# Transformer layer: windowed attention, pooling mixer and product-key expert feed-forward

A Trainium2 kernel in Tile, and a series of changes to it. Each change is traced through the code, then its result is given.

The kernel takes 512 tokens in four blocks of 128 through attention and pooling, then through a feed-forward over 16384 experts selected by product keys. Block 0 fetches its experts' rows by indirect DMA into the five `row` slots. For blocks 1 to 3, `u_part` computes all activations in 128 steps: block 1's go to `late`, while those of blocks 2 and 3 stay in on-chip tiles or go to `ahead`. The gates of blocks 2 and 3 are scattered with accumulation into `gate`, and `dense` multiplies them with the activations and runs the result against `v_experts` on the tensor engine. Semaphores and slot releases are generated from the recorded accesses; manual dependencies order the scatters head by head.

## The inputs

The reference program's inputs, by name, type and shape:

~~~text
x: float32 [1, 512, 1024]
ln_mix_g: float32 [1, 1024]
w_in: float32 [1, 1024, 3840]
b_in: float32 [1, 3840]
attn_sinks: float32 [1, 16]
w_attn_up: float32 [1, 1024, 1024]
w_pool_grp: float32 [1, 4, 128, 128]
pool_scale: float32 [1, 512]
w_pool_up: float32 [1, 512, 1024]
w_o: float32 [1, 1024, 1024]
ln_ffn_g: float32 [1, 1024]
w_query: float32 [1, 1024, 2048]
sub_keys: float32 [1, 8, 2, 128, 128]
u_experts: float32 [1, 16384, 1024]
v_experts: float32 [1, 16384, 1024]
ln_final_g: float32 [1024]
~~~

## The kernel

This version passes the check below. Parts that the changes do not touch are left out, as marked.

~~~python
from contextlib import ExitStack
import numpy as np
import concourse.bass as bass
import concourse.bacc as bacc
import concourse.tile as tile
from concourse import mybir
from concourse.bass_types import dram_disjoint_views
from concourse.bass_utils import run_bass_kernel_spmd
from concourse.masks import make_identity
F32 = mybir.dt.float32
F32R = mybir.dt.float32r
I32 = mybir.dt.int32
U32 = mybir.dt.uint32
AF = mybir.ActivationFunctionType
ALU = mybir.AluOpType
AX = mybir.AxisListType
P = 128
D = 1024
KD = D // P
SEQ = 512
NBLK = SEQ // P
TQ = 256
HEADS = 16
NEG = -1e30
WINDOWS = (2, 4, 8, 16)
PH = 8
TOPK = 16
NKEY = 128
SEGS = ((0, 1, 16, 0), (1, 1, 8, 16), (2, 1, 5, 24), (3, 1, 4, 29), (4, 1, 3, 33), (5, 3, 2, 36), (8, 8, 1, 42))
NCAND = 50
FEW = ((0, 1, 8, 0, 0), (1, 1, 4, 16, 8), (2, 1, 2, 24, 12), (3, 1, 2, 29, 14), (4, 1, 1, 33, 16), (5, 1, 1, 36, 17),
       (6, 1, 1, 38, 18), (7, 1, 1, 40, 19))
NFEW = 20
EPS = 1e-5
LOW = -3e38
GB = 0
LB = 1
VB = 2
NV = 2
TU = SEQ - P
NT = TU // P
TD = NV * P
NZ = 16
AJ = 4
NI = 4
R_A = 3.8
LAG = 8
T_Z, T_A, T_O, T_W, T_S = 7.0, 0.5, 2.0, 1.2, 0.0
BEHIND = 3
HP = 400
R_S = 1.5
U_S = 4
LOOK = 2
KEEP = 4
HELD = (64, 60)
SC = 1.4
RAW, ROWS, WB = 3, 5, 3
class Layer:
    def __init__(self, ctx, tc, a):
        self.ctx, self.tc, self.nc, self.a = ctx, tc, tc.nc, a
        nc = self.nc
        self.c = self.pool("const", 1)
        self.s = self.pool("small", 2)
        self.w = self.pool("wstream", 2)
        self.rows = self.pool("rows", ROWS, side="right", reuse_waits="tile")
        self.work, self.owed = [], 0.0
        self.xs = ExitStack()
        self.x = self.xs.enter_context(tc.tile_pool(name="xpair", bufs=1, side="right"))
        c = self.c
        self.ident = c.tile([P, P], F32, name="ident")
        make_identity(nc, self.ident)
        self.eps = c.tile([P, 1], F32, name="eps")
        nc.vector.memset(self.eps, EPS)
        nc.scalar.activation(self.s.tile([P, 1], F32, name="sd"), self.eps, AF.Sqrt)
        self.hg = c.tile([P, D], F32, name="hg")
        self.natg = c.tile([P, D], F32, name="natg")
        self.svg = c.tile([P, 16, TOPK], F32, name="svg")
        self.sig = c.tile([P, 16, TOPK], U32, name="sig")
        self.eig = c.tile([P, P], I32, name="eig")
        self.gwg = c.tile([P, P], F32, name="gwg")
        self.hspill = nc.dram_tensor("hspill", (NBLK - 1, P, D), F32, kind="Internal").ap()
        self.ahead = nc.dram_tensor("ahead", (NKEY, P, TD), F32, kind="Internal").ap()
        self.late = nc.dram_tensor("late", (NKEY * P * P, 1), F32, kind="Internal").ap()
        self.gate = nc.dram_tensor("gate", (NKEY * P * TD, 1), F32, kind="Internal").ap()
        self.parts = dram_disjoint_views(self.gate, NV * TOPK)
    def consts(self):
        a = self.a
        self.pscale = self.const("pscale", a["pool_scale"], [P, 4])
        self.wgrp = self.const("wgrp", a["w_pool_grp"], [P, 4, P])
        self.icnt = self.const("icnt", a["icnt"].partition_broadcast(P), [P, 4, 16])
        self.fewpos = self.const("fewpos", a["fewpos"].partition_broadcast(P), [P, NFEW])
        self.iota = self.const("iota", a["iota"].partition_broadcast(P), [P, P])
        self.tok = self.c.tile([P, NV], I32, name="tok")
        self.nc.sync.dma_start(out=self.tok, in_=a["tok"])
    def pool(self, name, bufs, **kw):
        return self.ctx.enter_context(self.tc.tile_pool(name=name, bufs=bufs, **kw))
    def const(self, name, src, shape):
        t = self.c.tile(shape, F32, name=name)
        self.nc.sync.dma_start(out=t, in_=src)
        return t
    def split(self, src, hi, lo):
        self.nc.scalar.copy(hi, src)
        self.low(src, hi, lo)
    def mm3(self, out, l, r, first, last):
        mm = self.nc.tensor.matmul
        mm(out, lhsT=l[0], rhs=r[0], start=first, stop=False)
        mm(out, lhsT=l[0], rhs=r[1], start=False, stop=False)
        mm(out, lhsT=l[1], rhs=r[0], start=False, stop=last)
    def low(self, src, hi, lo):
        self.lowered = self.nc.vector.tensor_tensor(lo, src, hi.bitcast(F32), op=ALU.subtract).ins
    def weights(self, src, late=False):
        raw, hi, lo = (self.w.tile([P, D], t, name="w" + n, tag="w" + n, bufs=b)
                       for n, t, b in (("r", F32, RAW), ("h", F32R, WB), ("l", F32R, WB)))
        self.nc.sync.dma_start(out=raw, in_=src)
        self.nc.scalar.copy(hi, raw)
        if not late:
            self.low(raw, hi, lo)
            return hi, lo
        return (hi, lo), lambda: self.low(raw, hi, lo)
    def plan(self, keys):
        self.keys, self.ready = list(keys), []
    def fetch(self, name, i, look=LOOK):
        while self.keys and len(self.ready) <= look:
            n, j = self.keys.pop(0)
            self.ready.append(((n, j), self.weights(self.a[n][j])))
        key, w = self.ready.pop(0)
        assert key == (name, i)
        return w
    def norm(self, x, g, out):
        nc = self.nc
        ss = self.s.tile([P, 1], F32, name="ss")
        nc.scalar.activation(out, x, AF.Square, accum_out=ss)
        sd = self.s.tile([P, 1], F32, name="sd")
        nc.scalar.activation(sd, ss, AF.Sqrt, bias=self.eps, scale=1.0 / D)
        r = self.s.tile([P, 1], F32, name="r")
        nc.vector.reciprocal(r, sd)
        nc.vector.scalar_tensor_tensor(out, x, r, g, op0=ALU.mult, op1=ALU.mult)
    def transpose_split(self, x, n, hi, lo):
        nc = self.nc
        ps = self.big([P, n, P], "tr")
        for k in range(n):
            nc.tensor.transpose(ps[:, k, :], x[:, k * P:(k + 1) * P], self.ident)
        self.split(ps, hi, lo)
    def pair(self, pool, tag, nt=TU):
        return tuple(pool.tile([P, KD, nt], F32R, name=tag + n, tag=tag + n, bufs=1) for n in "hl")
    def psum(self, ctx, name, nbig):
        self.ps = ctx.enter_context(self.tc.tile_pool(name=name, bufs=1, space=bass.MemoryType.PSUM))
        self.nbig, self.nmm = nbig, 8 - 2 * nbig
    def big(self, shape, name):
        return self.ps.tile(shape, F32, name=name, tag="big", bufs=self.nbig)
    def mm_tile(self, n):
        return self.ps.tile([P, n], F32, name="mm", tag="mm", bufs=self.nmm)
    def project(self, w, x, sl, nk=KD):
        ps = self.mm_tile(sl.stop - sl.start)
        for k in range(nk):
            c = slice(k * P, (k + 1) * P)
            self.mm3(ps, (w[0][:, c], w[1][:, c]), (x[0][:, k, sl], x[1][:, k, sl]), k == 0, k == nk - 1)
        return ps
    def z_block(self, f, xn, dst):
        w = self.fetch("w_in", f)
        ps = self.mm_tile(TU)
        for k in range(KD):
            if k == KD // 2:
                yield 1
            c = slice(k * P, (k + 1) * P)
            self.mm3(ps, (w[0][:, c], w[1][:, c]), (xn[0][:, k, :], xn[1][:, k, :]), k == 0, k == KD - 1)
        self.nc.scalar.activation(dst, ps, AF.Identity, bias=self.b_in[:, f:f + 1])
    def zq(self, mp, qs, xn, f):
        if f % 2 == 0:
            qs[f // 2] = mp.tile([P, 2, TU], F32, name="q", tag="q", bufs=3)
        return self.z_block(f, xn, qs[f // 2][:, f % 2, :])
    def tick(self, amount):
        for w in self.work:
            if not w.done:
                with self.tc.issue_after(self.lowered):
                    w.spend(amount)
                return
    def lead(self, mp, t2, t4, kT, vn, carry, g, prologue, rest, others):
        nc, a = self.nc, self.a
        one = self.m.tile([P, 3, KD, P], F32, name="mh", tag="mh", bufs=1)
        two = self.m.tile([P, 24, P], F32, name="ml", tag="ml", bufs=1)
        xT, att, mT = one[:, 0], one[:, 1], one[:, 2]
        gates, qa = two[:, :16], two[:, 16:]
        yT = mp.tile([P, 4, P], F32, name="yh", tag="yh", bufs=1)
        def raw(src):
            w = self.rows.tile([P, D], F32, name="row", tag="row")
            nc.sync.dma_start(out=w, in_=src)
            return w
        def mm(ps, w, x, nk=KD):
            for k in range(nk):
                nc.tensor.matmul(ps, lhsT=w[:, k * P:(k + 1) * P], rhs=x[:, k, :], start=k == 0, stop=k == nk - 1)
        def z(f, dst, w=None):
            if w is None:
                w = raw(a["w_in"][f])
            ps = self.mm_tile(P)
            mm(ps, w, xT)
            self.copied = nc.scalar.activation(dst, ps, AF.Identity, bias=self.b_in[:, f:f + 1])
        def across(src):
            ps = self.big([P, KD, P], "tr")
            for k in range(KD):
                nc.tensor.transpose(ps[:, k, :], src[:, k * P:(k + 1) * P], self.ident)
            nc.scalar.copy(xT, ps)
        def attended(c, po):
            nc.scalar.copy(att[:, c, :], po)
        def pooled(j, y):
            nc.vector.tensor_copy(yT[:, j, :], y)
        first = raw(a["w_in"][8]), raw(a["w_in"][9])
        rest()
        self.norm(self.hg, g, self.natg)
        across(self.natg)
        kz, vT = t2()[:, :P], t2()[:, :P]
        z(8, kz, first[0])
        for kv in range(2):
            for half in range(2):
                nc.scalar.dma_start(out=kT[half * 64:half * 64 + 64, kv, :P], in_=kz[kv * 64:kv * 64 + 64, :])
        z(9, vT, first[1])
        tp = self.mm_tile(P)
        nc.tensor.transpose(tp, vT, self.ident)
        nc.vector.tensor_copy(vn[:, 0, :], tp)
        active = []
        def step():
            for u in list(active):
                if next(u, 0) == 0:
                    active.remove(u)
        for f in range(8):
            z(f, qa[:, f, :])
            step()
            if f % 2:
# ... lines 229 to 231 left out
                if f == 5:
                    with self.tc.issue_after(self.copied.ins):
                        others()
        for j in range(4):
# ... lines 236 to 243 left out
        while active:
            step()
        with self.tc.issue_after(self.exp.ins):
            nc.scalar.activation(gates, gates, AF.Sigmoid)
        g2 = t4()
# ... lines 249 to 272 left out
        subk = mp.tile([P, 16, P], F32, name="sk", tag="sk", bufs=1)
        with self.tc.issue_after(self.exp.ins):
            nc.sync.dma_start(out=subk, in_=a["sub_keys"])
        last = None
        def match(i, qT):
            if i % 4 == 0:
                self.pss = self.mm_tile(4 * P).rearrange("p (i k) -> p i k", i=4)
            nc.tensor.matmul(self.pss[:, i % 4, :], lhsT=qT, rhs=subk[:, i, :], start=True, stop=True)
            if i % 4 == 3:
                sc = t4()[:, :4 * P].rearrange("p (i k) -> p i k", i=4)
                nc.scalar.copy(sc, self.pss)
                r = range(4)
                self.top16([sc[:, j, :] for j in r], [self.svg[:, i - 3 + j, :] for j in r],
                           [self.sig[:, i - 3 + j, :] for j in r])
        for i in range(16):
# ... lines 288 to 291 left out
            nc.scalar.copy(qT, ps)
            if last is not None:
                match(i - 1, last)
            last = qT
        match(i, last)
    def mixing(self, mp, xn):
# ... lines 298 to 309 left out
        def t2():
            return mp.tile([P, TU + 16], F32, name="t2", tag="t2", bufs=7)
        def t4():
            return mp.tile([P, D], F32, name="t4", tag="t4", bufs=4)
        def prologue(j):
            b = j
            if j < NT:
                rows = slice(b * P, (b + 1) * P)
                self.norm(xin[:, b, :], g, nat[:, b, :])
                self.transpose_split(nat[:, b, :], KD, xn[0][:, :, rows], xn[1][:, :, rows])
        def attended(tq):
            return lambda c, po: self.split(po, att[0][:, c, tq], att[1][:, c, tq])
        def pooled(j, y):
            self.split(y, yp[0][:, j, :], yp[1][:, j, :])
        qs = {}
        g = t4()
        self.mask = mp.tile([P, 2 * P], F32, name="mask", bufs=1)
        kT = mp.tile([P, 2, SEQ], F32, name="kT", bufs=1)
        vn = mp.tile([P, NBLK, P], F32, name="vn", bufs=1)
        carry = mp.tile([P, 4, 16], F32, name="carry", bufs=1)
        xin = mp.tile([P, NT, D], F32, name="xin", tag="al")
        nat = mp.tile([P, NT, D], F32, name="xnat", tag="ah")
        nc.sync.dma_start(out=self.hg, in_=a["x"][0, :P, :])
        nc.scalar.dma_start(out=g, in_=a["ln_mix_g"][0].partition_broadcast(P))
        def rest():
            self.b_in = self.const("b_in", a["b_in"], [P, 30])
            self.sinks = self.const("sinks", a["attn_sinks"][0].partition_broadcast(P), [P, HEADS])
            nc.sync.dma_start(out=self.mask, in_=a["mask"])
        def others():
            self.consts()
            for b in range(NT):
                nc.sync.dma_start(out=xin[:, b, :], in_=a["x"][0, (b + 1) * P:(b + 2) * P, :])
        self.lead(mp, t2, t4, kT, vn, carry, g, prologue, rest, others)
        def room():
            t = mp.tile([P, 2048], F32, name="sk", tag="sk", bufs=1)
            at = 0
            def take(n, shape, dt=F32):
                nonlocal at
                size = int(np.prod(shape[1:]))
                v = t[:, at:at + size]
                at += size
                if dt != F32:
                    v = v.bitcast(dt)
                if len(shape) == 3:
                    v = v.rearrange("p (a b) -> p a b", a=shape[1])
                return v
            return take
        def eq(shape):
            v = t4()[:, :int(np.prod(shape[1:]))]
            return v.rearrange("p (a b c) -> p a b c", a=shape[1], b=shape[2])
        self.work = [Background(self.select(room(), eq, self.svg, self.sig, self.eig, self.gwg)),
                     Background(self.gather(self.natg, self.eig, self.gwg))]
        def run(*steps):
            for s in steps:
                for _ in s:
                    pass
# ... lines 366 to 382 left out
        yp = tuple(mp.tile([P, 4, TU], F32R, name="y" + n, tag="y" + n, bufs=1) for n in "hl")
        gates = {}
        def gate(f):
            gates[f] = t2()[:, :TU]
            return self.z_block(f, xn, gates[f])
# ... lines 388 to 420 left out
        for o in range(KD):
# ... lines 422 to 432 left out
            with self.tc.issue_after(self.exp.ins):
                nc.scalar.activation(ga, ga, AF.Sigmoid)
            pa = self.project(self.fetch("w_attn_up", o), att, full)
            nc.vector.tensor_tensor(ga, pa, ga, op=ALU.mult)
            nc.vector.tensor_tensor(ga, ga, gp, op=ALU.add)
# ... lines 438 to 444 left out
    def attention(self, t4, b, quad, q, tq, kT, vn, put):
        nc = self.nc
        k0 = 0 if b else P
        w = 2 * P - k0
        kv = quad // 2
# ... lines 450 to 455 left out
        def t(n):
            return self.s.tile([P, 2, 2], F32, name=n)
# ... lines 458 to 461 left out
        mx, ng, sk, den = t("mx"), t("ng"), t("sk"), t("den")
        nc.vector.reduce_max(mx.rearrange("p a b -> p (a b)"), sm[:, :, k0:], axis=AX.X)
        nc.vector.tensor_tensor(mx, mx, snk, op=ALU.max)
        nc.vector.tensor_scalar(ng, mx, -1.0, None, op0=ALU.mult)
        nc.vector.tensor_tensor(sk, snk, mx, op=ALU.subtract)
        nc.scalar.activation(sk, sk, AF.Exp)
# ... lines 468 to 488 left out
        put(slice(2 * quad, 2 * quad + 2), po)
    def pooling(self, t2, g, n, carry, first, put):
        nc = self.nc
        pz = t2()[:, :n + 16]
        if first:
            nc.vector.memset(pz[:, :16], 0.0)
        else:
            nc.vector.tensor_copy(pz[:, :16], carry[:, g, :])
        yield pz[:, 16:]
        if first:
            nc.vector.tensor_copy(carry[:, g, :], pz[:, n:])
        win = WINDOWS[g]
# ... lines 501 to 507 left out
        nc.vector.scalar_tensor_tensor(pl, prev[:, 16:], 1.0 / win, pz[:, 16:], op0=ALU.mult, op1=ALU.subtract)
        if first:
            nc.vector.tensor_tensor(pl[:, :16], prev[:, 16:32], self.icnt[:, g, :], op=ALU.mult)
            nc.vector.tensor_tensor(pl[:, :16], pl[:, :16], pz[:, 16:32], op=ALU.subtract)
# ... lines 512 to 517 left out
    def residual(self, wp, mg, xn2):
        nc = self.nc
        nat = {}
        g = wp.tile([P, D], F32, name="gf")
        nc.scalar.dma_start(out=g, in_=self.a["ln_ffn_g"][0].partition_broadcast(P))
        wo = {0: self.fetch("w_o", 0)}
        def load(k):
            raw = self.w.tile([P, D], F32, name="wr", tag="wr", bufs=RAW)
            nc.sync.dma_start(out=raw, in_=self.a["w_o"][k])
            wo[k] = [wp.tile([P, D], F32R, name=f"wo{z}{k}") for z in "hl"]
            self.split(raw, *wo[k])
        def project(blocks):
            ps = [self.big([P, 2, 512], "ho") for _ in blocks]
            for k in range(KD):
                if k not in wo:
                    load(k)
                self.tick(T_W)
                for j, b in enumerate(blocks):
                    sl = slice((b - 1) * P, b * P)
                    for n in range(2):
                        c = slice(n * 512, (n + 1) * 512)
                        self.mm3(ps[j][:, n, :], (mg[0][:, k, sl], mg[1][:, k, sl]),
                                 (wo[k][0][:, c], wo[k][1][:, c]), k == 0, k == KD - 1)
            for j, b in enumerate(blocks):
                hb = wp.tile([P, D], F32, name="hb", tag="hb", bufs=2)
                nc.sync.dma_start(out=hb, in_=self.a["x"][0, b * P:(b + 1) * P, :])
                nc.vector.tensor_tensor(hb, ps[j].rearrange("p a b -> p (a b)"), hb, op=ALU.add)
                nc.sync.dma_start(out=self.hspill[b - LB], in_=hb)
                nat[b] = wp.tile([P, D], F32, name="nat", tag="nat", bufs=2)
                self.norm(hb, g, nat[b])
        def spread(blocks):
            for b in blocks:
                rows = slice((b - 1) * P, b * P)
                self.transpose_split(nat[b], KD, xn2[0][:, :, rows], xn2[1][:, :, rows])
        project((1, 2))
        project((3,))
        spread((1, 2, 3))
    def scores(self, xn2, tp, sv, si, subk):
        nc = self.nc
# ... lines 557 to 561 left out
        def match(i, qT):
# ... lines 563 to 570 left out
            for j in range(NT):
                b = LB + j
                sc = tp.tile([P, 4, P], F32, name="sc", tag="sc", bufs=2)
                nc.scalar.copy(sc, pss[n][j // 2][:, j % 2])
                self.top16([sc[:, i, :] for i in r], [sv[b][:, n + i, :] for i in r], [si[b][:, n + i, :] for i in r])
        last = None
        for i in range(16):
            qT = tp.tile([P, TU], F32, name="qT", tag="qT", bufs=2)
            if i in lead:
                w, ps = lead[i]
                nc.scalar.copy(qT[:, :TQ], ps)
                nc.scalar.copy(qT[:, TQ:], self.project(w, xn2, slice(TQ, TU)))
            else:
                nc.scalar.copy(qT, self.project(self.weights(self.a["w_query"][i]), xn2, slice(0, TU)))
            if i:
# ... lines 586 to 588 left out
            if i == 0:
                zero = tp.tile([P, D * 2], F32, name="zero", bufs=1)
# ... lines 591 to 594 left out
    def top16(self, src, vals, idx):
        v = self.nc.vector
        for s, x in zip(src, vals):
            v.max(x[:, :8], s)
        for s, x, i in zip(src, vals, idx):
            v.max_index(i[:, :8], x[:, :8], s)
        for s, x in zip(src, vals):
            v.match_replace(s, x[:, :8], s, LOW)
        for s, x in zip(src, vals):
            v.max(x[:, 8:], s)
        for s, x, i in zip(src, vals, idx):
            v.max_index(i[:, 8:], x[:, 8:], s)
    def select(self, t, wide, sv, si, ei, g):
        nc = self.nc
        v = nc.vector
        sf = t("sf", [P, 16, TOPK])
        v.tensor_copy(sf, si)
        svp = sv.rearrange("p (h t) k -> p h t k", t=2)
        sfp = sf.rearrange("p (h t) k -> p h t k", t=2)
        v.tensor_scalar(sfp[:, :, 0, :], sfp[:, :, 0, :], float(NKEY), None, op0=ALU.mult)
        cv, ce = t("cv", [P, PH, NCAND]), t("ce", [P, PH, NCAND])
        for src, dst in ((svp, cv), (sfp, ce)):
            for a0, na, n, off in SEGS:
                v.tensor_tensor(dst[:, :, off:off + na * n].rearrange("p h (a b) -> p h a b", a=na),
                                src[:, :, 0, a0:a0 + na].unsqueeze(3).to_broadcast([P, PH, na, n]),
                                src[:, :, 1, :n].unsqueeze(2).to_broadcast([P, PH, na, n]), op=ALU.add)
        fv, fi = t("fv", [P, PH, TOPK]), t("fi", [P, PH, TOPK], U32)
        yield 5 * SC
        for n in range(0, PH, 4):
            r = range(n, n + 4)
            self.top16([cv[:, i, :] for i in r], [fv[:, i, :] for i in r], [fi[:, i, :] for i in r])
            yield 3 * SC
        ff, ef = t("ff", [P, PH, TOPK]), t("ef", [P, PH, TOPK])
        v.tensor_copy(ff, fi)
        g = g.rearrange("p (h k) -> p h k", h=PH)
        v.tensor_tensor(g, fv, fv[:, :, 0:1].to_broadcast([P, PH, TOPK]), op=ALU.subtract)
        few = t("few", [P, PH, NFEW])
        for a0, na, n, off, at in FEW:
            v.tensor_copy(few[:, :, at:at + na * n], ce[:, :, off:off + na * n])
        for k0, k1, nh, pos, cand in ((0, 8, 4, self.fewpos, few), (8, 16, 2, self.iota[:, :NCAND], ce)):
            nk, w = k1 - k0, cand.shape[2]
            for h in range(0, PH, nh):
                if k0 == 8 and h == 0:
                    nc.scalar.activation(g, g, AF.Exp)
                hs, shape = slice(h, h + nh), [P, nh, nk, w]
# ... lines 640 to 642 left out
                v.tensor_tensor(eq, eq, cand[:, hs, :].unsqueeze(2).to_broadcast(shape), op=ALU.mult)
                v.reduce_sum(ef[:, hs, k0:k1], eq, axis=AX.X)
                yield (2.2 if k0 == 0 else 2.8) * SC
        v.tensor_copy(ei, ef.rearrange("p h k -> p (h k)"))
        den = t("gden", [P, PH])
        v.reduce_sum(den, g, axis=AX.X)
        v.reciprocal(den, den)
        v.tensor_tensor(g, g, den.unsqueeze(2).to_broadcast([P, PH, TOPK]), op=ALU.mult)
        yield SC
    def scatter(self, c, ea, g):
        sync, order = (mybir.DependencyInfo(k, mybir.DependencyReason.DATA)
                       for k in (mybir.DependencyClass.Sync, mybir.DependencyClass.NoSync))
        last = []
        for h in range(PH):
            now = []
            for k in range(TOPK):
                s = h * TOPK + k
                ins = self.nc.gpsimd.indirect_dma_start(
                    out=self.parts[c * TOPK + k], out_offset=bass.IndirectOffsetOnAxis(ap=ea[:, s:s + 1], axis=0),
                    in_=g[:, s:s + 1], in_offset=None, compute_op=ALU.add).ins
                for p in now[:1] if now else last:
                    self.tc.add_manual_dep(ins, p.name, order if now else sync, reason="one head after the other")
                now.append(ins)
                yield 1
            last = now
    def u_part(self, n, w, xn2):
        nc = self.nc
        ps = self.project(w, xn2, slice(0, TU))
        if n % AJ == 0:
            self.a1 = self.ga.tile([P, AJ, P], F32, name="a1", bufs=2)
        nc.scalar.activation(self.a1[:, n % AJ, :], ps[:, :P], AF.Gelu)
        if n % AJ == AJ - 1:
            nc.sync.dma_start(out=self.late.rearrange("(n j t) o -> n j (t o)", j=P, t=P)[n - AJ + 1:n + 1]
                              .rearrange("n j t -> j n t"), in_=self.a1)
        if self.room:
            self.room -= 1
            ga = self.held[n] = self.home.tile([P, TD], F32, name=f"gk{n}", bufs=1)
        else:
            ga = self.ga.tile([P, TD], F32, name="ga", tag="ga", bufs=4)
        nc.scalar.activation(ga, ps[:, P:], AF.Gelu)
        if n not in self.held:
            nc.sync.dma_start(out=self.ahead[n], in_=ga)
    def reload(self, n):
        if n in self.held:
            return self.held.pop(n)
        ga = self.ga.tile([P, TD], F32, name="gar", tag="gar", bufs=3)
        self.nc.sync.dma_start(out=ga, in_=self.ahead[n])
        return ga
    def gate_tile(self, n, q, parts=4):
        b = n // NI
        if q == 0:
            self.gts[b] = self.dp.tile([P, NI, TD], F32, name="gt", tag="gt", bufs=2)
        s = slice(q * NI // parts, (q + 1) * NI // parts)
        self.nc.sync.dma_start(out=self.gts[b][:, s],
                               in_=self.gate.rearrange("(n p t) o -> p n (t o)", p=P, t=TD)[:, n + s.start:n + s.stop])
    def v_mm(self, n, w, v, acc):
        for c in range(NV):
            sl = slice(c * P, (c + 1) * P)
            for i in range(2):
                cl = slice(i * 512, (i + 1) * 512)
                self.mm3(acc[c][:, i, :], (w[0][:, sl], w[1][:, sl]), (v[0][:, cl], v[1][:, cl]),
                         n == 0, n == NKEY - 1)
    def mix(self, m):
        nc, dp, gts = self.nc, self.dp, self.gts
        ga = self.reload(m)
        if m - m % NI + NI < NKEY:
            self.gate_tile(m - m % NI + NI, m % NI)
        wf, wh, wl = (dp.tile([P, TD], t, name="w" + k, tag="wf" + k)
                      for k, t in (("f", F32), ("h", F32R), ("l", F32R)))
        yield
        nc.vector.tensor_tensor(wf, ga, gts[m // NI][:, m % NI], op=ALU.mult)
        nc.scalar.copy(wh, wf)
        self.ws[m] = (wh, wl)
        yield
        self.low(wf, wh, wl)
    def v_load(self, m):
        self.vs[m], low = self.weights(self.a["v_experts"][m * P:(m + 1) * P, :], late=True)
        return low
    def open_dense(self):
        self.ws, self.vs, self.gts = {}, {}, {}
        v_low = self.v_load(0)
        for q in range(4):
            self.gate_tile(0, q)
        step = self.mix(0)
        next(step)
        def finish():
            v_low()
            for _ in step:
                pass
        return finish
    def dense(self, acc, fetch):
        rate = PH * TOPK / (NKEY - 3 - LAG)
        for n in range(NKEY):
            m = n + 1
            if m < NKEY:
                step = self.mix(m)
                next(step)
                next(step)
                v_low = self.v_load(m)
                if m >= LAG:
                    fetch.spend(rate)
                next(step, None)
                v_low()
            self.v_mm(n, self.ws.pop(n), self.vs.pop(n), acc)
    def rows_of(self, tab, ei, s):
        t = self.rows.tile([P, D], F32, name="row", tag="row")
        self.nc.gpsimd.indirect_dma_start(out=t, out_offset=None, in_=tab,
                                          in_offset=bass.IndirectOffsetOnAxis(ap=ei[:, s:s + 1], axis=0))
        return t
    def gather_late(self, ei, ea, g, z):
        nc = self.nc
        act = self.dp.tile([P, PH * TOPK], F32, name="act1", bufs=1)
        def elem(s):
            nc.gpsimd.indirect_dma_start(out=act[:, s:s + 1], out_offset=None, in_=self.late,
                                         in_offset=bass.IndirectOffsetOnAxis(ap=ea[:, s:s + 1], axis=0))
        for k in range(TOPK):
            elem(k)
        yield 1
        for h in range(PH):
            hs = slice(h * TOPK, (h + 1) * TOPK)
            nc.vector.tensor_tensor(act[:, hs], act[:, hs], g[:, hs], op=ALU.mult)
            for s in range(h * TOPK, (h + 1) * TOPK):
                if h + 1 < PH:
                    elem(s + TOPK)
                v = self.rows_of(self.a["v_experts"], ei, s)
                nc.vector.scalar_tensor_tensor(z, v, act[:, s:s + 1], z, op0=ALU.mult, op1=ALU.add)
                yield 1
    def gather(self, xn, ei, g):
        nc, a = self.nc, self.a
        act = self.s.tile([P, PH * TOPK], F32, name="act")
        z = self.hg
        lag = TOPK + BEHIND
        def dot(s):
            u = self.rows_of(a["u_experts"], ei, s)
            nc.vector.scalar_tensor_tensor(u, u, 1.0, xn, op0=ALU.mult, op1=ALU.mult, accum_out=act[:, s:s + 1])
        def add(s):
            v = self.rows_of(a["v_experts"], ei, s)
            nc.vector.scalar_tensor_tensor(z, v, act[:, s:s + 1], z, op0=ALU.mult, op1=ALU.add)
        for i in range(PH * TOPK + lag):
            if i < PH * TOPK:
                dot(i)
                yield 1
            if i >= lag and (i - lag) % TOPK == 0:
                hs = slice(i - lag, i - lag + TOPK)
                nc.scalar.activation(act[:, hs], act[:, hs], AF.Gelu)
                nc.vector.tensor_tensor(act[:, hs], act[:, hs], g[:, hs], op=ALU.mult)
            if i >= lag:
                add(i - lag)
                yield 1
    def final(self, b, y, g, acc=None):
        nc = self.nc
        t = self.rows.tile([P, D], F32, name="fin", tag="row")
        ss = self.s.tile([P, 2], F32, name="ssf")
        sd, r = (self.s.tile([P, 1], F32, name=n) for n in ("sdf", "rf"))
        halves = [slice(i * 512, (i + 1) * 512) for i in range(2)]
        for i, c in enumerate(halves):
            if acc is not None:
                nc.vector.tensor_tensor(y[:, c], acc[:, i, :], y[:, c], op=ALU.add)
            nc.scalar.activation(t[:, c], y[:, c], AF.Square, accum_out=ss[:, i:i + 1])
# ... lines 802 to 807 left out
    def run(self):
        nc, tc, a = self.nc, self.tc, self.a
        xn2 = self.pair(self.x, "x")
        with tc.tile_pool(name="merged", bufs=1) as self.m:
            with ExitStack() as ps, tc.tile_pool(name="mixing", bufs=1) as mp:
# ... lines 813 to 815 left out
            with tc.tile_pool(name="wo", bufs=1, reuse_waits="tile") as wp:
                self.residual(wp, mg, xn2)
        fetch = self.work[-1]
        self.ga = self.pool("ga", 2, reuse_waits="tile")
        self.held, self.home, self.room = {}, self.ga, KEEP
        with tc.tile_pool(name="route", bufs=1, side="right", reuse_waits="tile") as tp:
            def small(n, shape, dt=F32):
                return tp.tile(shape, dt, name=n, tag=n, bufs=1)
            def wide(shape):
                return tp.tile(shape, F32, name="eq", tag="k4", bufs=3)
            late_blocks = range(LB, NBLK)
            sv = {b: tp.tile([P, 16, TOPK], F32, name=f"sv{b}") for b in late_blocks}
            si = {b: tp.tile([P, 16, TOPK], U32, name=f"si{b}") for b in late_blocks}
            ei, gw, ea = ({b: self.ga.tile([P, P], t, name=f"{n}{b}", bufs=1) for b in late_blocks}
                          for n, t in (("ei", I32), ("gw", F32), ("ea", I32)))
            spread = Turns()
            def choose(b):
                yield from self.select(small, wide, sv[b], si[b], ei[b], gw[b])
                c = max(b - VB, 0)
                nc.vector.tensor_scalar(ea[b], ei[b], 7 if b == LB else 8, None, op0=ALU.logical_shift_left)
                nc.vector.tensor_tensor(ea[b], ea[b], self.tok[:, c:c + 1].to_broadcast([P, P]), op=ALU.bitwise_or)
                if b >= VB:
                    spread.queue.append(self.scatter(c, ea[b], gw[b]))
                yield 1
            ahead = 0
            def part():
                nonlocal ahead
                with tc.high_priority(HP):
                    w = self.weights(a["u_blocks"][ahead])
                    after = self.lowered
                self.u_part(ahead, w, xn2)
                ahead += 1
                return after
            with tc.tile_pool(name="score", bufs=1, side="right", reuse_waits="tile") as sp:
                subk = sp.tile([P, 16, P], F32, name="subk")
                nc.scalar.dma_start(out=subk, in_=a["sub_keys"])
                for i, _ in enumerate(self.scores(xn2, sp, sv, si, subk)):
                    if i % U_S == U_S - 1:
                        part()
                    self.tick(T_S)
            self.home, self.room = self.pool("held", 1, reuse_waits="tile"), HELD[0]
            bg = Background(choose(2), choose(3), choose(LB))
            rate = (2 * PH * TOPK - fetch.spent) / (NKEY - ahead - 4)
            while not bg.done:
                after = part()
                with tc.issue_after(after):
                    bg.spend(R_A)
                    fetch.spend(rate)
                    spread.spend(R_S)
        self.home, self.room = self.pool("more", 1, reuse_waits="tile"), HELD[1]
        late = (NV * PH * TOPK - spread.spent) / (NKEY - ahead - 4)
        while ahead < NKEY:
            with tc.issue_after(part()):
                fetch.spend(rate)
                spread.spend(late)
        spread.spend(1e9)
        fetch.spend(1e9)
        self.xs.close()
        with tc.tile_pool(name="dense", bufs=2, reuse_waits="tile") as self.dp:
            dp = self.dp
            acc = [self.big([P, 2, 512], "acc") for _ in range(NV)]
            gf = dp.tile([P, D], F32, name="gfin", bufs=1)
            nc.sync.dma_start(out=gf, in_=a["ln_final_g"].partition_broadcast(P))
            h1 = dp.tile([P, D], F32, name="h1", bufs=1)
            nc.sync.dma_start(out=h1, in_=self.hspill[0])
            mix = self.open_dense()
            late = Background(self.gather_late(ei[LB], ea[LB], gw[LB], h1))
            late.spend(0.01)
            mix()
            self.final(GB, self.hg, gf)
            with tc.manual_schedule(engines={mybir.EngineType.PE, mybir.EngineType.DVE, mybir.EngineType.Activation, mybir.EngineType.Pool}):
                self.dense(acc, late)
            late.spend(1e9)
            self.final(LB, h1, gf)
            for c in range(NV):
                hb = self.w.tile([P, D], F32, name="hb", tag="wr", bufs=RAW)
                nc.sync.dma_start(out=hb, in_=self.hspill[VB - LB + c])
                self.final(VB + c, hb, gf, acc[c])
class Background:
    def __init__(self, *steps):
        self.queue, self.credit, self.spent = list(steps), 0.0, 0.0
    def add(self, steps):
        self.queue.append(steps)
    @property
    def done(self):
        return not self.queue
    def spend(self, amount):
        self.credit += amount
        while self.credit > 0 and self.queue:
            cost = next(self.queue[0], None)
            if cost is None:
                self.queue.pop(0)
            else:
                self.credit -= cost
                self.spent += cost
class Turns(Background):
    def spend(self, amount):
        self.credit = min(self.credit + amount, 1e9)
        while self.credit > 0 and self.queue:
            cost = next(self.queue[0], None)
            if cost is None:
                self.queue.pop(0)
                continue
            self.credit -= cost
            self.spent += cost
            if self.spent % TOPK == 0:
                self.queue.append(self.queue.pop(0))
        if not self.queue:
            self.credit = min(self.credit, 0)
def blocks(w):
    k, n = w.shape[0] // P, w.shape[1] // P
    return w.reshape(k, P, n, P).transpose(2, 1, 0, 3).reshape(n, P, k * P)
def kernel(**inputs):
    x = {k: np.asarray(v) for k, v in inputs.items()}
    f = np.float32
    q, c = np.arange(P)[:, None], np.arange(2 * P)[None, :]
    rel = q + P - c
    t = np.arange(16)
    arrays = {
# ... lines 935 to 948 left out
        "u_experts": x["u_experts"][0],
        "u_blocks": x["u_experts"][0].reshape(NKEY, P, KD, P).transpose(0, 3, 2, 1).reshape(NKEY, P, D),
        "v_experts": x["v_experts"][0],
        "mask": np.where((rel >= 0) & (rel < P), 0.0, NEG).astype(f),
        "icnt": np.array([[1.0 / min(i + 1, w) for i in t] for w in WINDOWS], f),
        "iota": np.arange(P, dtype=f),
        "tok": np.arange(P, dtype=np.int32)[:, None] + P * np.arange(NV, dtype=np.int32)[None, :],
        "fewpos": np.concatenate([np.arange(off, off + na * n) for _, na, n, off, _ in FEW]).astype(f),
    }
    arrays = {k: np.ascontiguousarray(v) for k, v in arrays.items()}
    nc = bacc.Bacc("TRN2", target_bir_lowering=False, num_devices=1)
    a = {k: nc.dram_tensor(k, v.shape, mybir.dt.from_np(v.dtype), kind="ExternalInput").ap() for k, v in arrays.items()}
    a["out"] = nc.dram_tensor("out", (1, SEQ, D), F32, kind="ExternalOutput").ap()
# ... lines 962 to 966 left out
~~~

## The check

Each version is built for the chip and then run in the instruction-level simulator with its race detector on. The run must end, and the outputs must be finite and agree with the reference within bounds. A version can fail by a data race (a PSUM bank conflict among them), a semaphore race, a deadlock, NaN or inf, wrong values, a read of memory that it has not written, or a refusal by the build. The simulator fills memory that was never written with NaN and refuses most reads of bytes that still belong to an earlier tile. Tile gives a tile its slot at its first write; tiles of one tag take their slots in the order in which the code first writes them, while other ready work may be reordered; a deadlock over slots is found when the kernel is built.

## Change 1, to the kernel above

This one passes the check and is taken as given; a later change starts from it.

~~~diff
--- before.py
+++ after.py
@@ -63,7 +63,7 @@
         self.s = self.pool("small", 2)
         self.w = self.pool("wstream", 2)
         self.rows = self.pool("rows", ROWS, side="right", reuse_waits="tile")
-        self.work, self.owed = [], 0.0
+        self.work, self.before = [], None
         self.xs = ExitStack()
         self.x = self.xs.enter_context(tc.tile_pool(name="xpair", bufs=1, side="right"))
         c = self.c
~~~

## Change 2, to the kernel above

~~~diff
--- before.py
+++ after.py
@@ -48,7 +48,7 @@
 T_Z, T_A, T_O, T_W, T_S = 7.0, 0.5, 2.0, 1.2, 0.0
 BEHIND = 3
 HP = 400
-R_S = 1.5
+R_S, R_B = 2.4, 1.5
 U_S = 4
 LOOK = 2
 KEEP = 4
~~~

The change raises `R_S`, the credit that each pass of the `while not bg.done` loop gives to `spread`, from 1.5 to 2.4, and defines a constant `R_B`. Two things are to be checked: whether the denser scatters into `self.parts` still keep their head-by-head order and follow the zeroing of `gate`, and whether the Pool queue can still serve them between the `row` fetches without a circular wait.

For blocks 2 and 3 an address in `ea` is the expert number times 256 plus `tok`, which is the partition plus 128 times `c`, so one scatter's 128 elements differ. From a block's second head on, the first scatter of a head has a Sync edge to all 16 in `last`; the other 15 have a NoSync edge to `now[0]` on the same Pool queue. The Trainium skill (DMA: Bandwidth & Descriptors) puts a DMA's semaphore wait on the issuing sequencer, before dispatch, so those 15 also issue after the previous head has landed. `R_S` sets only how many steps one pass takes. The `zero` tile belongs to `scores`, which is exhausted before `bg` exists, so at any rate the scatters are recorded after the zeroing and keep their wait for it, and after `spread.spend(1e9)` all of the 256 scatters are traced, before `open_dense` reads `gate`.

A `row` fetch waits for the readers of the earlier `row` tile whose slot it takes. A scatter waits for `last` and for the writers of `ea` and `gw`. Each is traced earlier; no row reader needs a scatter and no scatter needs a row, so a denser mix closes no circle on Pool.

Verdict: it passes the check.

Result: the version passed the check.

## Change 3, to the kernel above

~~~diff
--- before.py
+++ after.py
@@ -705,8 +705,8 @@
     def mix(self, m):
         nc, dp, gts = self.nc, self.dp, self.gts
         ga = self.reload(m)
-        if m - m % NI + NI < NKEY:
-            self.gate_tile(m - m % NI + NI, m % NI)
+        if 0 < m % NI < 5 and m - m % NI + NI < NKEY:
+            self.gate_tile(m - m % NI + NI, m % NI - 1)
         wf, wh, wl = (dp.tile([P, TD], t, name="w" + k, tag="wf" + k)
                       for k, t in (("f", F32), ("h", F32R), ("l", F32R)))
         yield
~~~

In `mix`, the prefetch of the next block's gates is issued only when `0 < m % NI < 5`, and `gate_tile` receives `m % NI - 1` as its part number. Two things are to be checked: whether every part of each `gt` tile is loaded before `mix` multiplies by `gts[m // NI][:, m % NI]`, and whether a new `gt` tile takes its slot only after the old tile's last read.

With `parts=4` and `NI` 4, `gate_tile` takes `s = slice(q, q + 1)`, so one call fills one column of a `gt` tile. `open_dense` calls it with `q` 0 to 3 for block 0. In `mix`, `m % NI` is 0, 1, 2 or 3: the bound `< 5` excludes nothing, `0 <` drops the remainder 0, and the other three pass 0, 1 and 2. No call passes 3 for blocks 1 to 31.

The slots hold: `mix(5)` opens `gts[2]` in the slot of `gts[0]`, whose last read, in `mix(3)`, is traced earlier.

`mix(1)`, `mix(2)` and `mix(3)` load columns 0 to 2 of `gts[1]`, which `mix(4)` to `mix(6)` read. `mix(7)` then computes `wf` from `gts[m // NI][:, m % NI]`, column 3 of `gts[1]`. That tile is the first in the second `gt` slot, so no DMA from `gate` has written those bytes, and they still belong to what lay there before `dense` opened. On a chip, step 7's activations would be multiplied by leftover data.

Verdict: it reads memory that it has not written, or goes out of bounds.

Result: the version read memory that it had not written, or went out of bounds.

~~~text
RuntimeError: Attempt to read data for sbuf tensor gt_11501 (id: 1434) accessed memory that's potentially conflicting with
  - xl_86 (line 145, 
~~~

## Change 4, to the kernel above

~~~diff
--- before.py
+++ after.py
@@ -52,7 +52,7 @@
 U_S = 4
 LOOK = 2
 KEEP = 4
-HELD = (64, 60)
+HELD = (64, 56)
 SC = 1.4
 RAW, ROWS, WB = 3, 5, 3
 class Layer:
~~~

The change lowers the second entry of `HELD` from 60 to 56, so `u_part` keeps up to four fewer activation tiles in the pool `more`. Two things are to be checked: whether every `n` outside `self.held` has `ahead[n]` written before `reload` reads it into a `gar` tile, and whether the tiles of `dense`, placed after a smaller `more`, wait for the earlier owners of their bytes.

A kept tile is `[P, TD]` in F32, 1 KiB per partition, so up to four values of `n` move from `more` to `ahead`. One dictionary decides both sides: `u_part` stores to `self.ahead[n]` under `if n not in self.held`, and `reload` reads `self.ahead[n]` only when `n` is not in `self.held`. When the loop `while ahead < NKEY` ends, all 128 calls of `u_part` have been traced, before `open_dense`. The read is therefore recorded after the write and waits for its completion semaphore, the ordering that the Trainium skill (DMA: Bandwidth & Descriptors) requires between dependent DMAs. Each `mix` traces its multiply before the next `reload`, so a reused `gar` slot waits for a read already traced.

`dense` starts up to 4 KiB lower. `held` and `more` stay open, so no kept tile is overlaid. `score` and `route` ended with their `with` blocks and `xpair` at `self.xs.close()`. A tile's release depends on all its accesses, and those were traced before `dense` opened. None needs a tile of `dp`, so each first write there waits for work that can finish.

Verdict: it passes the check.

Result: the version passed the check.

## Change 5, to the kernel above

~~~diff
--- before.py
+++ after.py
@@ -52,7 +52,7 @@
 U_S = 4
 LOOK = 2
 KEEP = 4
-HELD = (64, 60)
+HELD = (64, 28)
 SC = 1.4
 RAW, ROWS, WB = 3, 5, 3
 class Layer:
~~~

The change lowers the second entry of `HELD` from 60 to 28, so `u_part` keeps up to 32 fewer activation tiles in `more` and sends others through `ahead`. Two things are to be checked: whether the tiles of `dense`, placed after a smaller `more`, can wait for their bytes' earlier owners without a cycle, and whether `ahead[n]` is written before each `reload` through the three `gar` slots.

The `dense` tiles printed take 22.5 KiB per partition: two `gt` of 4, six `w` tiles of 1, `gfin` and `h1` of 4 each, and `act1` of 0.5. `more` shrinks by up to 32 tiles of 1 KiB, so they start up to 32 KiB lower, in bytes whose earlier pools are all closed: `mixing`, `wo`, `score` and `route`, by their `with` blocks. A first write waits for the earlier owner's release, which depends on all its accesses. The last use of `xn2` is the `project` of the 128th `u_part`, traced before `dense` opens, and no such access takes a tile of `dp`. The waits all point back, so there is no cycle.

A step outside `self.held` writes a `ga` tile by `AF.Gelu` and stores it to `self.ahead[n]`. With four `ga` slots, the fifth tile waits for the first store. `reload(n)` is traced after every store and waits for the one to `ahead[n]`. The fourth `gar` tile waits for the multiply that read the first, and `mix` traces that multiply before any later `reload`.

Verdict: it passes the check.

Result: the version passed the check.

## Change 6, on top of change 1

~~~diff
--- before.py
+++ after.py
@@ -48,11 +48,11 @@
 T_Z, T_A, T_O, T_W, T_S = 7.0, 0.5, 2.0, 1.2, 0.0
 BEHIND = 3
 HP = 400
-R_S = 1.5
+R_S, R_B = 2.4, 1.5
 U_S = 4
 LOOK = 2
 KEEP = 4
-HELD = (64, 60)
+HELD = (64, 28)
 SC = 1.4
 RAW, ROWS, WB = 3, 5, 3
 class Layer:
@@ -663,8 +663,14 @@
                 for p in now[:1] if now else last:
                     self.tc.add_manual_dep(ins, p.name, order if now else sync, reason="one head after the other")
                 now.append(ins)
+                self.queued(ins)
                 yield 1
             last = now
+    def queued(self, ins):
+        if self.before is not None:
+            info = mybir.DependencyInfo(mybir.DependencyClass.NoSync, mybir.DependencyReason.DATA)
+            self.tc.add_manual_dep(ins, self.before.name, info, reason="fetches and scatters in program order")
+        self.before = ins
     def u_part(self, n, w, xn2):
         nc = self.nc
         ps = self.project(w, xn2, slice(0, TU))
@@ -746,15 +752,16 @@
             self.v_mm(n, self.ws.pop(n), self.vs.pop(n), acc)
     def rows_of(self, tab, ei, s):
         t = self.rows.tile([P, D], F32, name="row", tag="row")
-        self.nc.gpsimd.indirect_dma_start(out=t, out_offset=None, in_=tab,
-                                          in_offset=bass.IndirectOffsetOnAxis(ap=ei[:, s:s + 1], axis=0))
+        self.queued(self.nc.gpsimd.indirect_dma_start(
+            out=t, out_offset=None, in_=tab, in_offset=bass.IndirectOffsetOnAxis(ap=ei[:, s:s + 1], axis=0)).ins)
         return t
     def gather_late(self, ei, ea, g, z):
         nc = self.nc
         act = self.dp.tile([P, PH * TOPK], F32, name="act1", bufs=1)
         def elem(s):
-            nc.gpsimd.indirect_dma_start(out=act[:, s:s + 1], out_offset=None, in_=self.late,
-                                         in_offset=bass.IndirectOffsetOnAxis(ap=ea[:, s:s + 1], axis=0))
+            self.queued(nc.gpsimd.indirect_dma_start(
+                out=act[:, s:s + 1], out_offset=None, in_=self.late,
+                in_offset=bass.IndirectOffsetOnAxis(ap=ea[:, s:s + 1], axis=0)).ins)
         for k in range(TOPK):
             elem(k)
         yield 1
@@ -854,14 +861,17 @@
                         part()
                     self.tick(T_S)
             self.home, self.room = self.pool("held", 1, reuse_waits="tile"), HELD[0]
-            bg = Background(choose(2), choose(3), choose(LB))
-            rate = (2 * PH * TOPK - fetch.spent) / (NKEY - ahead - 4)
+            first, bg = Background(choose(2)), Background(choose(3), choose(LB))
             while not bg.done:
                 after = part()
                 with tc.issue_after(after):
-                    bg.spend(R_A)
-                    fetch.spend(rate)
-                    spread.spend(R_S)
+                    if not first.done:
+                        first.spend(R_A)
+                        rate = (2 * PH * TOPK - fetch.spent) / (NKEY - ahead - 4)
+                    else:
+                        bg.spend(R_B)
+                        fetch.spend(rate)
+                        spread.spend(R_S)
         self.home, self.room = self.pool("more", 1, reuse_waits="tile"), HELD[1]
         late = (NV * PH * TOPK - spread.spent) / (NKEY - ahead - 4)
         while ahead < NKEY:
~~~

The change chains all fetches and scatters in program order through `queued`, runs `choose(2)` alone first, alters the rates, and lowers the second `HELD` entry to 28. Two things are to be checked: whether the order fixed through `self.before` forms no cycle with the `row` slots and the scatters' waits, and whether `dense` tiles, after a smaller `more`, wait for their bytes' earlier owners.

`queued` gives each indirect DMA after the first a NoSync edge to the one traced before it; all are on `gpsimd`, so the edge fixes issue order only. A `row` fetch waits for the readers of the earlier `row` tile whose slot it takes, and `dot`, `add` and `gather_late` trace a reader directly after its fetch. In `gather_late` that reader also needs its head's 16 `elem` fetches, all traced before the head's first row. A scatter's Sync edges go to `last`, traced earlier in its generator. `issue_after(after)` touches only the vector engine. Every edge points to an earlier instruction, so none closes a cycle. `rate` is set in the `first` branch before the other uses it.

The printed costs of `choose` sum to 39.64: 11 passes at 3.8, then 53 at 1.5 for the other two, 64 in all. `held` takes 64 tiles of 1 KiB and `more` 28, 92 together, as 32 and 60 did in the version it starts from. `dense` thus keeps its place. Its first writes wait for the earlier owners of their bytes, in closed pools such as `route` and `xpair`, whose accesses are all traced earlier.

Verdict: it passes the check.

Result: the version passed the check.

## Change 7, on top of change 4

~~~diff
--- before.py
+++ after.py
@@ -705,8 +705,8 @@
     def mix(self, m):
         nc, dp, gts = self.nc, self.dp, self.gts
         ga = self.reload(m)
-        if m - m % NI + NI < NKEY:
-            self.gate_tile(m - m % NI + NI, m % NI)
+        if 0 < m % NI < 5 and m - m % NI + NI < NKEY:
+            self.gate_tile(m - m % NI + NI, m % NI - 1)
         wf, wh, wl = (dp.tile([P, TD], t, name="w" + k, tag="wf" + k)
                       for k, t in (("f", F32), ("h", F32R), ("l", F32R)))
         yield
~~~

The change guards the gate prefetch in `mix` with `0 < m % NI < 5` and passes `m % NI - 1` to `gate_tile`, moving part 0's load one step later. Two things are to be checked: whether a `gt` tile's slot is free of readers when part 0 is loaded, and whether the calls for each block cover all the parts that `mix` later reads from `gts`.

`gate_tile` makes a new `gt` tile when `q == 0`, and with the shift that happens at remainder 1. `mix(4b + 1)` thus opens `gts[b + 1]`. With `bufs=2` it takes the slot of `gts[b - 1]`, last read by the multiply in `mix(4b - 1)`, traced two steps earlier. The slot is free of readers once that multiply is done, and the load waits for it.

With `NI` 4 and `parts=4`, `s` is the single column `q`, so a block needs calls with 0, 1, 2 and 3. `m % NI` never exceeds 3, so `m % NI - 1` never exceeds 2, and remainder 0 makes no call. Only block 0 is complete, from the four calls in `open_dense`.

Columns 0 to 2 of `gts[1]` serve `mix(4)`, `mix(5)` and `mix(6)`. `mix(7)` multiplies `ga` by column 3, which no DMA filled. The second `gt` slot has held no other tile, so the vector engine reads bytes still owned by a tile from before `dense` opened. On a chip those leftover values would enter `wf` as gates.

Verdict: it reads memory that it has not written, or goes out of bounds.

Result: the version read memory that it had not written, or went out of bounds.

~~~text
RuntimeError: Attempt to read data for sbuf tensor gt_11505 (id: 1434) accessed memory that's potentially conflicting with
  - xh_85 (line 145, 
~~~
